# A change to a kernel

A Trainium2 kernel in Tile. Each change is traced through the code before it is run; then its result is given, and at the end why.

## The inputs

From the reference program:

~~~python
D_MODEL = 1024
BATCH = 1
SEQ = 2048
DEPTH = 1
DEC_BATCH = 1
DEC_SEQ = 32
PAST_LEN = 512
CHUNK = 64
WINDOW = 128
WINDOW_CHUNKS = WINDOW // CHUNK
ATTN_WIDTH = D_MODEL // 2
SSM_WIDTH = D_MODEL - ATTN_WIDTH
HEAD_DIM = 64
N_HEADS = ATTN_WIDTH // HEAD_DIM
N_KV_HEADS = 2
GQA_REP = N_HEADS // N_KV_HEADS
SSM_CH = 16
SSM_GROUPS = SSM_WIDTH // SSM_CH
SSM_STATE = 64
D_FF = -(-8 * D_MODEL // (3 * 256)) * 256
ROPE_THETA = 10000.0
EPS = 1e-6
Q_COLS = N_HEADS * HEAD_DIM
KV_COLS = N_KV_HEADS * HEAD_DIM
IN_COLS = Q_COLS + 2 * KV_COLS + SSM_WIDTH
kernel_name = "hybrid_streaming_s5_swa_step"
~~~

The reference program's inputs, by name, type and shape:

~~~text
x_prompt: float32 [1, 2048, 1024]
x_sample: float32 [1, 32, 1024]
cache_k: float32 [1, 1, 128, 2, 64]
cache_v: float32 [1, 1, 128, 2, 64]
state_ssm: float32 [1, 1, 32, 64, 2]
c_prompt: float32 [1, 1024]
c_sample: float32 [1, 1024]
w_ada: float32 [1, 1024, 6144]
b_ada: float32 [1, 6144]
ln1_g: float32 [1, 1024]
w_in: float32 [1, 1024, 1280]
q_norm_g: float32 [1, 64]
k_norm_g: float32 [1, 64]
attn_sinks: float32 [1, 8]
ssm_A_re: float32 [1, 32, 64]
ssm_A_im: float32 [1, 32, 64]
ssm_log_dt: float32 [1, 32]
ssm_B_re: float32 [1, 32, 64, 16]
ssm_B_im: float32 [1, 32, 64, 16]
ssm_C_re: float32 [1, 32, 16, 64]
ssm_C_im: float32 [1, 32, 16, 64]
ssm_D: float32 [1, 512]
ssm_glu_w: float32 [1, 512, 512]
ssm_glu_b: float32 [1, 512]
attn_out_g: float32 [1, 512]
ssm_out_g: float32 [1, 512]
w_out: float32 [1, 1024, 1024]
ln2_g: float32 [1, 1024]
w_gate: float32 [1, 1024, 2816]
w_up: float32 [1, 1024, 2816]
w_down: float32 [1, 2816, 1024]
~~~

## The kernel

This version passes the check below. Parts that the changes do not touch are left out, as marked.

~~~python
import math
from contextlib import ExitStack
import concourse.bass as bass
import concourse.tile as tile
from concourse import mybir
from concourse._compat import with_exitstack
F32 = mybir.dt.float32
F32R = mybir.dt.float32r
I32 = mybir.dt.int32
AF = mybir.ActivationFunctionType
ALU = mybir.AluOpType
AX = mybir.AxisListType
MULT, ADD, SUB = ALU.mult, ALU.add, ALU.subtract
D = 1024
KD = D // 128
SEQ = 2048
DEC = 32
NPT = SEQ // 128
NT = NPT + 1
NTOK = SEQ + DEC
HD = 64
NH = 8
QC = 512
KVC = 128
QKV = QC + 2 * KVC
INC = QKV + 512
FF = 2816
KF = FF // 128
EPS = 1e-6
G = 32
LC = 8
NCH = SEQ // LC
NSC = DEC // LC
# ... lines 34 to 39 stand in the diff
    ctx: ExitStack, tc: tile.TileContext,
    x_prompt, x_sample, cache_k, cache_v, state_ssm, c_prompt, c_sample,
    w_ada, b_ada, ln1_g, w_in, q_norm_g, k_norm_g, attn_sinks,
    ssm_A_re, ssm_A_im, ssm_log_dt, ssm_B_re, ssm_B_im, ssm_C_re, ssm_C_im,
    ssm_D, ssm_glu_w, ssm_glu_b, attn_out_g, ssm_out_g, w_out,
    ln2_g, w_gate, w_up, w_down, c_pack, c_rope,
    y_prompt, y_sample, k_prompt, v_prompt, ssm_prompt, k_sample, v_sample, ssm_sample,
    dbg=None, upto="F",
):
    nc = tc.nc
    V, A, P, PE, SP = nc.vector, nc.scalar, nc.gpsimd, nc.tensor, nc.sync
    dbg = dbg or {}
    def tt(e, out, a, b, op):
        e.tensor_tensor(out, a, b, op=op)
    def ts(e, out, a, s1, s2=None, op0=MULT, op1=ADD):
        if s2 is None:
            e.tensor_scalar(out, a, s1, None, op0=op0)
        else:
            e.tensor_scalar(out, a, s1, s2, op0=op0, op1=op1)
    def stt(out, a, s, b, op0, op1):
        V.scalar_tensor_tensor(out, a, s, b, op0=op0, op1=op1)
    def act(out, a, func=AF.Copy, **kw):
        A.activation(out, a, func, **kw)
    def f(a):
        return a.bitcast(F32)
    def cp(e, out, a):
        if e is A:
            act(out, a)
        else:
            e.tensor_copy(out, a)
    def split(hi, lo, src, eh, el):
        cp(eh, hi, src)
        tt(el, lo, src, f(hi), SUB)
    def mm(out, lhsT, rhs, start, stop):
        PE.matmul(out, lhsT, rhs, start=start, stop=stop)
    def mm3(out, ah, al, bh, bl, start, stop):
        mm(out, ah, bh, start, False)
        mm(out, ah, bl, False, False)
        mm(out, al, bh, False, stop)
    const = ctx.enter_context(tc.tile_pool(name="const", bufs=1))
# ... lines 80 to 87 stand in the diff
    gr_d = dram.tile([2, 5, D], F32, name="gr_d")
    kp_d = dram.tile([16, G, 256], F32, name="kp_d")
    hT_d = dram.tile([len(LATE), 2, 128, KD * 128], F32, name="hT_d")
    cpk = const.tile([128, 514], F32, name="cpk")
    ident = cpk[:, 0:128]
    jrot = cpk[:, 128:256]
# ... lines 94 to 105 stand in the diff
    sh2 = const.tile([128, 8, 2], F32, name="sh2")
    r8 = const.tile([128, G], F32, name="r8")
    zh = const.tile([128, G, 2], F32, name="zh")
    nsink = const.tile([128, 4], F32, name="nsink")
    nsinks = const.tile([128, 2], F32, name="nsinks")
    r2 = const.tile([128, NT], F32, name="r2")
    small = const.tile([16, G], F32, name="small")
    qin = ExitStack()
    pq = qin.enter_context(tc.tile_pool(name="pq", bufs=1, reuse_waits="tile"))
    pqt = qin.enter_context(tc.tile_pool(name="pqt", bufs=1, reuse_waits="tile"))
    ain = ExitStack()
    pqs = ain.enter_context(tc.tile_pool(name="pqs", bufs=2, space=bass.MemoryType.PSUM, reuse_waits="tile"))
    def qbank(nm="qp"):
        return pqs.tile([128, 512], F32, tag="q", name=nm)
    def kbank(nm="kp"):
        return pqs.tile([128, 512], F32, tag="k", name=nm, bufs=1)
    pa = ain.enter_context(tc.tile_pool(name="pa", bufs=1))
    px = ain.enter_context(tc.tile_pool(name="px", bufs=1))
    pst1 = ain.enter_context(tc.tile_pool(name="pst1", bufs=2, space=bass.MemoryType.PSUM))
    psu = ain.enter_context(tc.tile_pool(name="psu", bufs=1, space=bass.MemoryType.PSUM))
    psb = ain.enter_context(tc.tile_pool(name="psb", bufs=1, space=bass.MemoryType.PSUM))
    def bank(shape, dt=F32, nm="bg"):
        return psb.tile(shape, dt, tag="bg", name=nm)
    def abank(shape, dt=F32, nm="ad"):
        return psb.tile(shape, dt, tag="ad", name=nm)
    def tbank(shape, dt=F32, nm="tr"):
        return pst1.tile(shape, dt, tag="tr", name=nm)
    def advance(g, n=1):
        for _ in range(n):
            if next(g, None) is None:
                return
    pp = ain.enter_context(tc.tile_pool(name="pp", bufs=1, reuse_waits="tile"))
    p0 = tc.tile_pool(name="p0", bufs=1, reuse_waits="tile")
    pz = p0.__enter__()
    csl = px.tile([128, D], F32, tag="xg", name="csl", bufs=3)[0:2]
# ... lines 141 to 144 left out
    cth = px.tile([128, D], F32, tag="xg", name="cth", bufs=3)[0:2]
    act(cth, csl, AF.Tanh, scale=0.5)
# ... lines 147 to 172 left out
    def x_load(j):
        if j >= NT:
            return
        x = px.tile([128, D], F32, tag="xg", name="xg", bufs=3)
        if j < NPT:
            SP.dma_start(x, x_prompt[0, j * 128:(j + 1) * 128])
        else:
            P.memset(x, 0.0)
            SP.dma_start(x[0:DEC], x_sample[0])
        xt[j] = x
    def x_steps(p):
        tl = [j for j in (2 * p, 2 * p + 1) if j < NT]
        xs = []
        hs = [px.tile([128, 2, KD, 128], F32R, tag=t, name=t, bufs=2) for t in ("hh", "hl")]
        rs = px.tile([128, 3, 2], F32, tag="rs", name="rs", bufs=2)
# ... lines 188 to 198 left out
    def ada_vectors(i, row, getbank):
        which, half = divmod(i, 2)
        pb = getbank([128, 4, 2], nm="adv")
        for q in range(4):
            mm(pb[:, q], row[:, q * 128:(q + 1) * 128], sel, True, True)
        ks = slice(half * 4, half * 4 + 4)
        if which in (0, 3):
            V.tensor_copy((sh1 if which == 0 else sh2)[:, ks], pb)
        else:
            gv = vecs[:, 0:8] if which == 1 else vecs[:, 8:16]
            stt((sc1 if which == 1 else sc2)[:, ks], pb, 1.0,
                gv[:, ks].unsqueeze(2).to_broadcast([128, 4, 2]), ADD, MULT)
    def ada_first():
# ... lines 212 to 239 stand in the diff
    def ada_blocks(blocks, el):
        todo = [(i, k) for i in blocks for k in range(KD)]
        wfs, whl, acc = {}, {}, {}
        def load(n):
            if n < len(todo):
                i, k = todo[n]
                wf = psx.tile([128, 512], F32, tag="wf", name="adw", bufs=3)
                SP.dma_start(wf, w_ada[0, k * 128:(k + 1) * 128, i * 512:(i + 1) * 512])
                wfs[n] = wf
        def cut(n):
            if n < len(todo):
                wh = psx.tile([128, 512], F32R, tag="wh", name="adh", bufs=2)
                wl = psx.tile([128, 512], F32R, tag="wl", name="adl", bufs=2)
# ... lines 253 to 285 left out
    ek = pa.tile([128, 2, 9, 16], F32, name="ek")
# ... lines 287 to 289 left out
        def tmp(shape, tag, nm, bufs=1):
            return pp.tile(shape, F32, tag=tag, name=nm, bufs=bufs)
# ... lines 292 to 359 left out
        rr = scr()
# ... lines 361 to 403 left out
        for _ in range(3):
# ... lines 405 to 486 left out
        hr, hi = (ehi[:, i, q].unsqueeze(2).to_broadcast([128, 16, 16]) for i in range(2))
# ... lines 488 to 506 left out
        def lb(x, k0, k1, step=1):
# ... lines 508 to 514 left out
        def put(sp, o, w=128):
# ... lines 516 to 534 left out
        kb = bank([16, 4, 128], nm="kb")
# ... lines 536 to 556 left out
        pb = bank([128, 4, 128], nm="pbv")
# ... lines 558 to 563 left out
        for sp, o in ((sh, 768), (sl, 960)):
# ... lines 565 to 586 left out
    xg = x_steps(0)
    bg2 = ssm_background()
    ada_first()
    wuh = pa.tile([128, KD, 512], F32R, name="wuh")
    wul = pa.tile([128, KD, 512], F32R, name="wul")
    for k in range(KD):
        wf = wur[k // 4][:, k % 4]
# ... lines 594 to 600 stand in the diff
        for k in range(KD):
            for h in range(2):
                cs = slice(h * 384, (h + 1) * 384)
                wf = psx.tile([128, 512], F32, tag="wf", name="wqf", bufs=3)[:, 0:384]
                SP.dma_start(wf, w_in[0, k * 128:(k + 1) * 128, cs])
                split(wqh[k][:, cs], wql[k][:, cs], wf, A, V if k % 2 else P)
                yield 1
    gq = pq.tile([128, 2, 128], F32, name="gq")
    for i, gn in enumerate((q_norm_g, k_norm_g)):
# ... lines 610 to 614 left out
    psx = ain.enter_context(tc.tile_pool(name="psx", bufs=1, reuse_waits="tile"))
# ... lines 616 to 620 left out
    def qkv_steps(j, h):
# ... lines 622 to 629 left out
            rb = pqt.tile([128, 512], F32, tag="rb", name="rb")[:, 0:w]
# ... lines 631 to 644 left out
        sq = pqt.tile([128, 640], F32, tag="sq", name="sq")
        act(sq[:, 0:512], qp, AF.Square)
        act(sq[:, 512:640], kp[:, 0:128], AF.Square)
        ms = pqt.tile([128, 3, 10], F32, tag="ms", name="ms")
# ... lines 649 to 655 left out
        SP.dma_start(qkv_d[j * 128:j * 128 + n], o[0:n])
        if j == NPT - 1:
            SP.dma_start(k_prompt[0, 0].rearrange("t h d -> t (h d)"), o[:, 512:640])
            SP.dma_start(v_prompt[0, 0].rearrange("t h d -> t (h d)"), o[:, 640:768])
        if j == NPT:
            SP.dma_start(k_sample[0, 0].rearrange("t h d -> t (h d)"), o[0:n, 512:640])
            SP.dma_start(v_sample[0, 0].rearrange("t h d -> t (h d)"), o[0:n, 640:768])
# ... lines 663 to 669 stand in the diff
        cp(A, us, ub)
        SP.dma_start(u_d[j * 128:j * 128 + n], us[0:n])
    def proj_steps(j):
        h = ht.pop(j)
        if j in LATE:
            for i in range(2):
                SP.dma_start(hT_d[LATE.index(j), i], f(h[i]).rearrange("p k n -> p (k n)"))
# ... lines 677 to 689 left out
    for _ in xg:
        pass
    for p in range((NT + 1) // 2):
        xg = x_steps(p + 1) if 2 * p + 2 < NT else iter(())
# ... lines 694 to 703 left out
        for _ in xg:
            pass
    for _ in bg1:
        pass
    for _ in bg2:
# ... lines 709 to 725 left out
    class Flow:
        def __init__(self, make, n, width, lag):
            self.make, self.n, self.width, self.lag = make, n, width, lag
            self.next, self.live = 0, []
        def step(self, limit=10 ** 6):
            if (self.next < min(self.n, limit) and len(self.live) < self.width
                    and (not self.live or self.live[-1][1] >= self.lag)):
                self.live.append([self.make(self.next), 0, self.next])
                self.next += 1
            for g in list(self.live):
                g[1] += 1
                if next(g[0], None) is None:
                    self.live.remove(g)
            return bool(self.live) or self.next < self.n
        def done(self):
# ... lines 741 to 746 stand in the diff
    def mbank(shape, dt=F32, nm="mb", tag="mb", bufs=2):
        return bs1.tile(shape, dt, tag=tag, name=nm, bufs=bufs)
    gsm = pss.tile([128, NSC, G], F32, name="gsm", bufs=1)
    xf1 = pss.tile([128, 2, G], F32, name="xf1", bufs=1)
    xf2 = pss.tile([128, 2, G], F32, name="xf2", bufs=1)
    GB = 8
    bt_ = {}
    def ssm_batch(b):
# ... lines 755 to 761 stand in the diff
            cp(A, us[:, h].rearrange("c g l h -> c l g h"), ur_.rearrange("c l (g h) -> c l g h", h=16))
# ... lines 763 to 776 stand in the diff
            SP.dma_start(ec[64 * h:64 * h + 64], e_d[g])
        Th, Tl, M1h, M1l, M2h, M2l = (sm[:, 128 * i:128 * i + 128] for i in range(6))
        up = mbank([128, XC], nm="up")
        yield 1
        for b in range(2):
            PE.transpose(up[:, 128 * b:128 * b + 128], us[:, b, gi_].rearrange("c l h -> c (l h)"), ident)
# ... lines 783 to 800 left out
        xs = []
        for i, (e, xf) in enumerate(((P, xf1), (P if g % 2 else V, xf2))):
# ... lines 803 to 805 left out
            xh, xl = part(f"xh{i}"), part(f"xl{i}")
            split(xh, xl, x, A, V)
            xs.append((xh, xl))
        yield 1
        y = mbank([128, XC], nm="y", tag="y")
        mm3(y, Th, Tl, uh, ul, True, False)
# ... lines 812 to 830 stand in the diff
    def ssm_start(g):
# ... lines 832 to 838 stand in the diff
        fd.step()
# ... lines 840 to 927 stand in the diff
                         attn_sinks[0:1].rearrange("o (a b) -> o a b", b=2)[:, :, h].to_broadcast([64, 4]))
        SP.dma_start(nsinks[32 * h:32 * h + 32, :],
# ... lines 930 to 941 stand in the diff
        act(hi, kf.unsqueeze(2).to_broadcast([n, 2, 2, HD]))
        tt(V, ks[0:n, :, 1], kf.unsqueeze(2).to_broadcast([n, 2, 2, HD]), f(hi), SUB)
        kb = bbank([128, 4, 128], F32R, nm="kb")
# ... lines 945 to 966 stand in the diff
                PE.transpose(pt[:, kb, i * 128:(i + 1) * 128], pbuf[:, kv * npair + i, kb * 128:kb * 128 + 128], ident)
# ... lines 968 to 999 stand in the diff
            qb = bbank([128, 4, 128], F32R, nm="qb")
            for i in range(4):
                PE.transpose(qb[:, i, 0:n], qs[0:n, hb * 4 + i], identr[0:n, 0:n])
# ... lines 1003 to 1011 stand in the diff
            vpt = [vprev[0], vcur]
# ... lines 1013 to 1120 stand in the diff
        h2s[sb] = h2
        for pr in range(3 if sb == 3 else 2):
            xs, nt, n, s, c0 = [], 2, 128, 0, pr * 256
            if pr == 2:
                nt, n, s, c0 = 1, DEC, 1, 512
            t0 = 4 * sb + 2 * pr
            for j in range(nt):
                x = ph2.tile([128, D], F32, tag="xf", name="xf", bufs=2)
                SP.dma_start(x[0:n], x1_d[(t0 + j) * 128:(t0 + j) * 128 + n])
                xs.append(x)
            yield 1
# ... lines 1132 to 1170 stand in the diff
    pf2 = ctx.enter_context(tc.tile_pool(name="pf2", bufs=2, reuse_waits="tile"))
    fs1 = ctx.enter_context(tc.tile_pool(name="fs1", bufs=7, space=bass.MemoryType.PSUM, reuse_waits="tile"))
    def fbank(shape, dt=F32, nm="fb"):
# ... lines 1174 to 1180 stand in the diff
        wl = pf2.tile([128, D], F32R, tag="fl", name="fl", bufs=3)
        a, b = src.shape[1:]
        SP.dma_start(wf.rearrange("p (a b) -> p a b", a=a), src)
        split(wh, wl, wf, A, V)
        return wh.rearrange("p (a b) -> p a b", a=a), wl.rearrange("p (a b) -> p a b", a=a)
    def ffn_block(sb):
        last = sb == 3
        ncol = 512 + (DEC if last else 0)
        h2h, h2l = h2s.pop(sb)
        hg = h2_steps(sb + 1, fhbank) if sb < 3 else iter(())
# ... lines 1191 to 1209 left out
        cols = [(128 * i, 0, 128) for i in range(4)]
# ... lines 1211 to 1226 left out
                xr = pf2.tile([128, 512], F32, tag="xr", name="xr")
# ... lines 1228 to 1233 left out
        for _ in hg:
# ... lines 1235 to 1262 left out
def kernel(**inputs):
# ... lines 1264 to 1271 left out
    for name in _INS + ["c_pack", "c_rope"]:
        a = _np.ascontiguousarray(inputs[name] if name in inputs else consts[name])
        arrays[f"in_{name}_dram"] = a
        args.append(nc.dram_tensor(f"in_{name}_dram", a.shape, _mybir.dt.from_np(a.dtype), kind="ExternalInput").ap())
    for i, shape in enumerate(_OUTS):
        args.append(nc.dram_tensor(f"out_{i}_dram", shape, F32, kind="ExternalOutput").ap())
# ... lines 1278 to 1281 left out
~~~

## The check

Each version is built for the chip and then run in the instruction-level simulator with its race detector on. The run must end, and the outputs must be finite and agree with the reference within bounds. A version can fail by a data race, a semaphore race, a deadlock, NaN or inf, wrong values, a read of memory that it has not written, or a refusal by the build. The simulator fills memory that was never written with NaN and refuses most reads of bytes that still belong to an earlier tile. Tile gives a tile its slot at its first write; tiles of one tag take their slots in the order in which the code first writes them, while other ready work may be reordered; a deadlock over slots is found when the kernel is built.

## Change 1, to the kernel above

~~~diff
--- before.py
+++ after.py
@@ -34,6 +34,10 @@
 XC = NCH + 1 + NSC + 1
 SM = 1152
 MAGIC = 12582912.0
+CB = 3
+NATT = 6
+ASTART = 0
+CWS = 2
 LATE = [0, 1, 2, 3, 4, 5]
 @with_exitstack
 def hybrid_kernel(
@@ -80,8 +84,8 @@
     dram = ctx.enter_context(tc.tile_pool(name="dram", bufs=1, space=bass.MemoryType.DRAM))
     qkv_d = dram.tile([NTOK, QKV], F32, name="qkv_d")
     u_d = dram.tile([NTOK, 512], F32, name="u_d")
-    g_d = dram.tile([NTOK, 512], F32, name="g_d")
-    att_d = dram.tile([NTOK, 512], F32, name="att_d")
+    gt_d = dram.tile([512, LC, NCH], F32, name="gt_d")
+    gs_d = dram.tile([DEC, 512], F32, name="gs_d")
     x1_d = dram.tile([NTOK, D], F32, name="x1_d")
     sm_d = dram.tile([G, 128, SM], F32, name="sm_d")
     e_d = dram.tile([G, HD, 2, XC], F32, name="e_d")
@@ -94,12 +98,16 @@
     sel = cpk[0:5, 256:258]
     selb = [cpk[0:5, 258 + 128 * s:386 + 128 * s] for s in range(2)]
     identr = const.tile([128, 128], F32R, name="identr")
-    mhalf = const.tile([128, 1], F32, name="mhalf")
+    cols = const.tile([128, 8], F32, name="cols")
+    mhalf, ones, epsv = cols[:, 0:1], cols[:, 2:4], cols[:, 4:6]
     V.memset(mhalf, -0.5)
+    V.memset(ones, 1.0)
+    V.memset(epsv[:, 0:1], EPS)
+    V.memset(epsv[:, 1:2], 4.0 * EPS)
     def rpow(out, ss, n, eps, scr):
         ts(P, scr, ss, 1.0 / n, eps)
         tt(P, out, scr, mhalf[0:scr.shape[0]].to_broadcast(list(scr.shape)), ALU.pow)
-    vecs = const.tile([128, 24], F32, name="vecs")
+    vecs = const.tile([128, 28], F32, name="vecs")
     sc1 = const.tile([128, 8, 2], F32, name="sc1")
     sh1 = const.tile([128, 8, 2], F32, name="sh1")
     sc2 = const.tile([128, 8, 2], F32, name="sc2")
@@ -212,28 +220,33 @@
         acc = [qbank(), qbank(), kbank()]
         acc.append(psu.tile([128, 512], F32, tag="ub", name="adf"))
         rows = [pz.tile([5, 512], F32, name=f"adr{i}") for i in range(4)]
-        for i in range(4):
-            SP.dma_start(rows[i][4:5], b_ada[0:1, i * 512:(i + 1) * 512])
         for k in range(KD):
+            if k == 3:
+                for i in range(4):
+                    SP.dma_start(rows[i][4:5], b_ada[0:1, i * 512:(i + 1) * 512])
+            if k == 7:
+                x_load(0)
+                x_load(1)
+                advance(xg)
             for i in (2, 3, 0, 1):
                 wf = wq_tile("wqh" if k % 2 else "wql", 2 * (k // 2 % 2) * 2 + i, F32)[:, 0:512]
                 wh = pz.tile([128, 512], F32R, tag="adfh", name="adfh", bufs=2)
                 wl = pz.tile([128, 512], F32R, tag="adfl", name="adfl", bufs=2)
                 SP.dma_start(wf, w_ada[0, k * 128:(k + 1) * 128, i * 512:(i + 1) * 512])
-                split(wh, wl, wf, A, P if i == 1 else V)
+                split(wh, wl, wf, A, V)
                 mm(acc[i], cst[:, k], wh, k == 0, False)
                 mm(acc[i], cst[:, k], wl, False, k == KD - 1)
-        x_load(0)
-        x_load(1)
-        vrow = pz.tile([24, 128], F32, name="vrow")
+        vrow = pz.tile([28, 128], F32, name="vrow")
         SP.dma_start(vrow[0:8], ln1_g[0].rearrange("(k p) -> k p", p=128))
         SP.dma_start(vrow[8:16], ln2_g[0].rearrange("(k p) -> k p", p=128))
         SP.dma_start(vrow[16:20], attn_out_g[0].rearrange("(k p) -> k p", p=128))
         SP.dma_start(vrow[20:24], ssm_out_g[0].rearrange("(k p) -> k p", p=128))
-        pv = tbank([128, 24])
-        PE.transpose(pv, vrow, ident[0:24, 0:24])
+        SP.dma_start(vrow[24:28], ssm_glu_b[0].rearrange("(k p) -> k p", p=128))
+        pv = tbank([128, 28])
+        PE.transpose(pv, vrow, ident[0:28, 0:28])
         V.tensor_copy(vecs, pv)
-        advance(xg, 2)
+        ts(V, vecs[:, 24:28], vecs[:, 24:28], 0.5)
+        advance(xg)
         for i in (2, 3, 0, 1):
             V.tensor_copy(rows[i][0:4], acc[i][0:4])
             ada_vectors(i, rows[i], tbank)
@@ -594,7 +607,7 @@
         SP.dma_start(wf, w_in[0, k * 128:(k + 1) * 128, QKV:INC])
         split(wuh[:, k], wul[:, k], wf, A, V if k % 2 else P)
         advance(xg)
-        advance(bg2)
+    advance(bg2, 8)
     wqh, wql = ([wq_tile(t, k) for k in range(KD)] for t in ("wqh", "wql"))
     x_load(2)
     def wq_steps():
@@ -663,7 +676,7 @@
         yield 1
     def u_steps(j, h):
         n = 128 if j < NPT else DEC
-        ub = psu.tile([128, 512], F32, tag="ub", name="ub")
+        ub = qbank() if j in LATE else psu.tile([128, 512], F32, tag="ub", name="ub")
         yield from product(ub, h, [wuh[:, k] for k in range(KD)], [wul[:, k] for k in range(KD)], 0, 512)
         yield 1
         us = psx.tile([128, 512], F32, tag="us", name="us")
@@ -741,6 +754,8 @@
             return min([g[2] for g in self.live], default=self.next)
     pqs = qin.enter_context(tc.tile_pool(name="pqs", bufs=1, space=bass.MemoryType.PSUM, reuse_waits="tile"))
     pdh = qin.enter_context(tc.tile_pool(name="pdh", bufs=2, reuse_waits="tile"))
+    ptop = ExitStack()
+    pat = ptop.enter_context(tc.tile_pool(name="pat", bufs=1, reuse_waits="tile", side="right"))
     sin = ExitStack()
     pss = sin.enter_context(tc.tile_pool(name="pss", bufs=4, reuse_waits="tile", side="right"))
     bs1 = sin.enter_context(tc.tile_pool(name="bs1", bufs=1, space=bass.MemoryType.PSUM, reuse_waits="tile", side="right"))
@@ -755,7 +770,6 @@
         c0 = slice(128 * b, 128 * b + 128)
         us = pss.tile([128, 2, GB, LC, 16], F32, tag="us", name="us", bufs=2)
         uss = pss.tile([6, GB, LC, 16], F32, tag="uss", name="uss", bufs=2)
-        go = pss.tile([128, 2, LC, 128], F32, tag="go", name="go", bufs=2)
         for h in range(2):
             ur_ = pss.tile([128, LC, 128], F32, tag="ur", name="ur", bufs=2)
             SP.dma_start(ur_, u_d[h * 1024:(h + 1) * 1024, c0].rearrange("(c l) d -> c l d", l=LC))
@@ -763,14 +777,14 @@
         usr = pss.tile([128, LC, 128], F32, tag="ur", name="usr", bufs=2)[0:6]
         V.memset(usr, 0.0)
         SP.dma_start(usr[1:5], u_d[SEQ:NTOK, c0].rearrange("(c l) d -> c l d", l=LC))
-        P.tensor_copy(uss.rearrange("c g l h -> c l g h"), usr.rearrange("c l (g h) -> c l g h", h=16))
-        bt_[b] = (us, uss, go)
+        cp(A, uss.rearrange("c g l h -> c l g h"), usr.rearrange("c l (g h) -> c l g h", h=16))
+        bt_[b] = (us, uss)
     def part(t, dt=F32R):
         return pss.tile([128, XC], dt, tag=t, name=t)
     def ssm_group(g):
         b_, gi_ = divmod(g, GB)
-        us, uss, go = bt_[b_]
-        sm = pss.tile([128, SM], F32R, tag="sm", name="sm", bufs=3)
+        us, uss = bt_[b_]
+        sm = pss.tile([128, SM], F32R, tag="sm", name="sm", bufs=4)
         SP.dma_start(f(sm), sm_d[g])
         ec = pss.tile([128, 2, XC], F32, tag="ec", name="ec")
         for h in range(2):
@@ -812,19 +826,9 @@
         mm3(y, M1h, M1l, *xs[0], False, False)
         mm3(y, M2h, M2l, *xs[1], False, True)
         g2 = t
-        act(g2, y, AF.Square, scale=math.sqrt(0.044715))
-        stt(g2, g2, 1.0, y, ADD, MULT)
-        act(g2, g2, AF.Tanh, scale=math.sqrt(2.0 / math.pi))
-        stt(g2, g2, 1.0, y, ADD, MULT)
-        yield 1
-        gp = mbank([128, 2, 128], nm="gp")
-        for b in range(2):
-            PE.transpose(gp[:, b], g2[:, 128 * b:128 * b + 128], ident)
-        cp(A, go[:, :, :, 16 * gi_:16 * gi_ + 16], gp.rearrange("p b (l h) -> p b l h", l=LC))
-        if gi_ == GB - 1:
-            for h in range(2):
-                SP.dma_start(g_d[h * 1024:(h + 1) * 1024, 128 * b_:128 * b_ + 128].rearrange("(c l) d -> c l d", l=LC),
-                             go[:, h])
+        act(g2, y, AF.Gelu_apprx_tanh)
+        yield 1
+        SP.dma_start(gt_d[16 * g:16 * g + 16].rearrange("h l c -> l h c"), g2[:, 0:256])
         P.tensor_copy(gsm[:, :, g], g2[:, 257:261])
         yield 1
     ssm_batch(0)
@@ -832,7 +836,7 @@
         if g % GB == 2 and g // GB < 3:
             ssm_batch(g // GB + 1)
         return ssm_group(g)
-    fm = Flow(ssm_start, G, 5, 1)
+    fm = Flow(ssm_start, G, 6, 1)
     fd = Flow(deferred, len(LATE), 1, 0)
     fm.step()
     while fm.step() and fd.step():
@@ -840,88 +844,16 @@
     while fd.step():
         pass
     qin.close()
-    cw = ExitStack()
-    pcw = cw.enter_context(tc.tile_pool(name="pcw", bufs=1, reuse_waits="tile"))
-    pct = tc.tile_pool(name="pct", bufs=2, reuse_waits="tile")
-    pcs = pct.__enter__()
-    woh = [pcw.tile([128, D], F32R, name=f"woh{k}") for k in range(KD)]
-    wol = [pcw.tile([128, D], F32R, name=f"wol{k}") for k in range(KD)]
-    glh = pcw.tile([128, 4, 512], F32R, name="glh")
-    gll = pcw.tile([128, 4, 512], F32R, name="gll")
-    glb = pcw.tile([128, 512], F32, name="glb")
-    SP.dma_start(glb, ssm_glu_b[0:1, :].to_broadcast([128, 512]))
-    def gate_rows(which, pool, tmp, getbank):
-        gb = pool.tile([128, 2, D], F32, name=f"gb{which}")
-        grow = tmp.tile([5, D], F32, name=f"grow{which}", bufs=1)
-        SP.dma_start(grow, gr_d[which])
-        for s in range(2):
-            for h in range(2):
-                b = getbank([128, 512])
-                mm(b, selb[s], grow[:, h * 512:(h + 1) * 512], True, True)
-                cp(A, gb[:, s, h * 512:(h + 1) * 512], b)
-        return gb
-    g1b = gate_rows(0, pcw, pcs, mbank)
-    def c_weights():
-        yield 1
-        for k in range(4):
-            wf = pcs.tile([128, 512], F32, tag="cwf", name="cwf")
-            SP.dma_start(wf, ssm_glu_w[0, k * 128:(k + 1) * 128])
-            split(glh[:, k], gll[:, k], wf, A, V)
-            yield 1
-        for k in range(KD):
-            for h in range(2):
-                hs_ = slice(h * 512, (h + 1) * 512)
-                wf = pcs.tile([128, 512], F32, tag="cwf", name="cwf")
-                SP.dma_start(wf, w_out[0, k * 128:(k + 1) * 128, hs_])
-                act(woh[k][:, hs_], wf, scale=vecs[:, 16 + k:17 + k])
-                stt(wol[k][:, hs_], wf, vecs[:, 16 + k:17 + k], f(woh[k][:, hs_]), MULT, SUB)
-            yield 1
-    cg = c_weights()
-    n = 0
-    while fm.step():
-        n += 1
-        if n % 3:
-            advance(cg)
-    for _ in cg:
-        pass
-    gsp = mbank([128, 128], nm="gsp")
-    PE.transpose(gsp, gsm.rearrange("p c g -> p (c g)"), ident)
-    gss = pcs.tile([128, 128], F32, name="gss", bufs=1)
-    V.tensor_copy(gss, gsp)
-    for c in range(NSC):
-        SP.dma_start(g_d[SEQ + LC * c:SEQ + LC * c + LC].rearrange("l (g h) -> g l h", h=16),
-                     gss[32 * c:32 * c + 32].rearrange("g (l h) -> g l h", l=LC))
-    fp = mbank([128, 64], nm="fp")
-    mm(fp, ident, xf1.rearrange("p s g -> p (s g)"), True, False)
-    mm(fp, jrot, xf2.rearrange("p s g -> p (s g)"), False, True)
-    fsb = pcs.tile([128, 64], F32, name="fsb", bufs=1)
-    V.tensor_copy(fsb, fp)
-    fp2 = mbank([64, 128], nm="fp2")
-    PE.transpose(fp2, fsb, ident)
-    fin = pcs.tile([64, HD, 2], F32, name="fin", bufs=1)
-    V.tensor_copy(fin.rearrange("g p t -> g t p"), fp2.rearrange("g (t p) -> g t p", t=2))
-    SP.dma_start(ssm_prompt[0, 0], fin[0:32])
-    SP.dma_start(ssm_sample[0, 0], fin[32:64])
-    pct.__exit__(None, None, None)
-    sin.close()
-    if upto == "B":
-        cw.close()
-        return
-    cin = ExitStack()
-    pc1 = cin.enter_context(tc.tile_pool(name="pc1", bufs=1, reuse_waits="tile"))
-    pc2 = cin.enter_context(tc.tile_pool(name="pc2", bufs=2, reuse_waits="tile"))
-    cs1 = cin.enter_context(tc.tile_pool(name="cs1", bufs=2, space=bass.MemoryType.PSUM, reuse_waits="tile"))
-    def cbank(shape, dt=F32, nm="cb"):
-        return cs1.tile(shape, dt, tag="cb", name=nm, bufs=4)
-    bbank = cbank
-    def obank(shape, dt=F32, nm="co"):
-        return cs1.tile(shape, dt, tag="co", name=nm, bufs=1)
     bin_ = ExitStack()
-    pb_ = bin_.enter_context(tc.tile_pool(name="pb", bufs=1, reuse_waits="tile", side="right"))
-    pb2 = bin_.enter_context(tc.tile_pool(name="pb2", bufs=2, reuse_waits="tile", side="right"))
-    as2 = bin_.enter_context(tc.tile_pool(name="as2", bufs=1, space=bass.MemoryType.PSUM, reuse_waits="tile", side="right"))
-    def vbank():
-        return as2.tile([128, 2, 256], F32, tag="ops", name="ops")
+    pb_ = bin_.enter_context(tc.tile_pool(name="pb", bufs=1, reuse_waits="tile"))
+    pb2 = bin_.enter_context(tc.tile_pool(name="pb2", bufs=2, reuse_waits="tile"))
+    as2 = bin_.enter_context(tc.tile_pool(name="as2", bufs=2, space=bass.MemoryType.PSUM, reuse_waits="tile"))
+    turn, CBANK = [0], []
+    def bbank(shape, dt=F32, nm="ab"):
+        turn[0] += 1
+        if CBANK and turn[0] % 3:
+            return CBANK[0](shape, dt, nm)
+        return as2.tile(shape, dt, tag="ab", name=nm)
     for h in range(4):
         if h < 2:
             SP.dma_start(nsink[64 * h:64 * h + 64, :],
@@ -930,12 +862,9 @@
                      attn_sinks[0:1].rearrange("o (a b) -> o a b", b=4)[:, :, h].to_broadcast([32, 2]))
     ts(V, nsink, nsink, -1.0)
     ts(V, nsinks, nsinks, -1.0)
-    kts = pb_.tile([128, 4, 160], F32R, name="kts")
     pe_ = [pb_.tile([128, 4, 256], F32, name=f"pbuf{o}") for o in range(2)]
-    psm = pb_.tile([128, 2, 256], F32, name="psm")
     P.memset(pe_[0][:, :, 192:256], 0.0)
     P.memset(pe_[1][:, :, 0:64], 0.0)
-    P.memset(psm[:, :, 160:256], 0.0)
     def kv_split(kf, vf, dst, n):
         ks = pb2.tile([128, 2, 2, 2, HD], F32R, tag="ks", name="ks", bufs=1)
         hi = ks[0:n, :, 0]
@@ -945,22 +874,28 @@
         for i in range(4):
             PE.transpose(kb[:, i, 0:n], ks[0:n, i // 2, i % 2].rearrange("t a d -> t (a d)"), identr[0:n, 0:n])
         cp(A, dst, f(kb[:, :, 0:n]))
-        vs = pb2.tile([128, 2, 128], F32R, tag="vs", name="vs", bufs=4)
-        split(vs[0:n, :, 0:64], vs[0:n, :, 64:128], vf, A, P)
+        vs = pb2.tile([128, 2, 2, 2, HD], F32R, tag="vs", name="vs", bufs=4)
+        hi = vs[0:n, :, 0]
+        act(hi, vf.unsqueeze(2).to_broadcast([n, 2, 2, HD]))
+        tt(P, vs[0:n, :, 1], vf.unsqueeze(2).to_broadcast([n, 2, 2, HD]), f(hi), SUB)
         return vs
-    def softmax(sp, pbuf, lo, hi, m, ns):
-        st_ = pb2.tile([128, 5, 4], F32, tag="st", name="st")
-        nm, sm_, ek = st_[:, 0, 0:m], st_[:, 1, 0:m], st_[:, 2, 0:m]
-        V.tensor_reduce(nm, sp[:, 0:m, lo:hi], AX.X, ALU.max, negate=True)
+    def softmax(sp, pbuf, lo, hi, ns):
+        m = sum(x.shape[1] for x in sp)
+        mk = m // len(sp)
+        st_ = pb2.tile([128, 3, 4], F32, tag="st", name="st")
+        nm, sm_, ek = (st_[:, i, 0:m] for i in range(3))
+        for kv, x in enumerate(sp):
+            V.tensor_reduce(nm[:, kv * mk:kv * mk + mk], x[:, :, lo:hi], AX.X, ALU.max, negate=True)
         tt(V, nm, nm, ns, ALU.min)
         for i in range(m):
-            act(pbuf[:, i, lo:hi], sp[:, i, lo:hi], AF.Exp, bias=nm[:, i:i + 1], accum_out=sm_[:, i:i + 1])
+            act(pbuf[:, i, lo:hi], sp[i // mk][:, i % mk, lo:hi], AF.Exp, bias=nm[:, i:i + 1], accum_out=sm_[:, i:i + 1])
         tt(V, ek, nm, ns, SUB)
         act(ek, ek, AF.Exp)
         tt(V, sm_, sm_, ek, ADD)
         V.reciprocal(sm_, sm_)
         tt(P, pbuf[:, 0:m, lo:hi], pbuf[:, 0:m, lo:hi], sm_.unsqueeze(2).to_broadcast([128, m, hi - lo]), MULT)
-    def pv_part(pbuf, vlist, kbs, npair, ncol, ob, kv):
+    def p_split(pbuf, kbs, npair, kv):
+        nc_ = npair * 128
         pt = bbank([128, 2, 256], nm="pt")
         for i in range(npair):
             for kb in kbs:
@@ -968,32 +903,35 @@
         th = pb2.tile([128, 2, 256], F32R, tag="th", name="th")
         tl = pb2.tile([128, 2, 256], F32R, tag="tl", name="tl")
         k0, k1 = kbs[0], kbs[-1] + 1
-        split(th[:, k0:k1, 0:ncol], tl[:, k0:k1, 0:ncol], pt[:, k0:k1, 0:ncol], A, V)
-        n = 2 * len(kbs)
-        c = 0
-        for kb in kbs:
-            kn = vlist[kb][1]
-            for x in (th, tl):
-                mm(ob[:, kv, 0:ncol], vlist[kb][0][0:kn, kv], x[0:kn, kb, 0:ncol], c == 0, c == n - 1)
-                c += 1
-    def att_out(osb, n, row0):
-        at = pb2.tile([128, NH, HD], F32, tag="at", name="at")
-        for hb in range(2):
-            tb_ = bbank([128, 4, 128], nm="ob")
-            for i in range(4):
-                PE.transpose(tb_[0:n, i], osb[:, hb * 4 + i, 0:n], ident)
-            V.tensor_reduce(at[0:n, hb * 4:hb * 4 + 4], tb_[0:n].rearrange("t h (a d) -> t h d a", a=2), AX.X, ADD)
-        SP.dma_start(att_d[row0:row0 + n], at[0:n].rearrange("t h d -> t (h d)"))
+        split(th[:, k0:k1, 0:nc_], tl[:, k0:k1, 0:nc_], pt[:, k0:k1, 0:nc_], A, V)
+        return th, tl
+    def p_values(parts, vlist, kbs, npair, out):
+        w = npair * 128
+        ob = bbank([128, 2 * w], nm="ob")
+        n = 3 * len(kbs)
+        for kv in range(2):
+            th, tl = parts[kv]
+            c = 0
+            for kb in kbs:
+                vs, kn = vlist[kb]
+                vh, vl = (vs[0:kn, kv, i].rearrange("t a d -> t (a d)") for i in range(2))
+                for a, b in ((vh, th), (vl, th), (vh, tl)):
+                    mm(ob[:, kv * w:kv * w + w], a, b[0:kn, kb, 0:w], c == 0, c == n - 1)
+                    c += 1
+        obv = ob.rearrange("p (m x q) -> p m x q", m=4, x=2)
+        for x in range(2):
+            cp(V if x else A, out[64 * x:64 * x + 64], obv[64 * x:64 * x + 64, :, x])
     vprev = [None, None]
+    atts = {}
     def attention_tile(j):
         n = 128 if j < NPT else DEC
-        qkv = pb2.tile([128, QKV], F32, tag="qkv", name="qkv")
+        qkv = pb2.tile([128, QKV], F32, tag="qkv", name="qkv", bufs=1)
         SP.dma_start(qkv[0:n], qkv_d[j * 128:j * 128 + n])
         yield 1
         qs = pb2.tile([128, NH, 128], F32R, tag="qs", name="qs", bufs=1)
         qv = qkv[0:n, 0:512].rearrange("p (h d) -> p h d", d=HD)
         split(qs[0:n, :, 0:64], qs[0:n, :, 64:128], qv, A, P)
-        qt = pb2.tile([128, NH * 128], F32R, tag="qt", name="qt")
+        qt = pb2.tile([128, NH * 128], F32R, tag="qt", name="qt", bufs=1)
         qw = n // 2 if j < NPT else n
         qtv = qt[:, 0:NH * n].rearrange("p (o h q) -> p h o q", h=NH, q=qw)
         for hb in range(2):
@@ -1003,9 +941,10 @@
             cp(V if hb else A, qtv[:, hb * 4:hb * 4 + 4], f(qb[:, :, 0:n]).rearrange("p h (o q) -> p h o q", q=qw))
         kf = qkv[0:n, 512:640].rearrange("p (h d) -> p h d", d=HD)
         vf = qkv[0:n, 640:768].rearrange("p (h d) -> p h d", d=HD)
-        osb = pb2.tile([128, NH, 128], F32, tag="osb", name="osb")
+        kt = pb2.tile([128, 4, 256], F32R, tag="kt", name="kt")
+        att = pat.tile([128, 4, 128], F32, tag="att", name="att", bufs=NATT)
+        atts[j] = att
         if j < NPT:
-            kt = pb2.tile([128, 4, 256], F32R, tag="kt", name="kt")
             vcur = kv_split(kf, vf, kt[:, :, 128:256], n)
             if j:
                 V.tensor_copy(kt[:, :, 0:128], f(vprev[1][:, :, 128:256]))
@@ -1013,108 +952,217 @@
             vprev[0], vprev[1] = vcur, kt
             yield 1
             vlist = [(vpt[0], 128), (vcur, 128)]
+            kbs = (0, 1) if j else (1,)
             for o in range(2):
                 lo, hi = (64 * o, 192 + 64 * o) if j else (128, 192 + 64 * o)
-                sp = as2.tile([128, 4, 256], F32, tag="s", name="s")
+                sp = [bbank([128, 2, 256], nm="s") for _ in range(2)]
                 for pr in range(4):
                     for x in range(2):
-                        mm(sp[:, pr, lo:hi], qt[:, 512 * o + 128 * pr:512 * o + 128 * pr + 128],
+                        mm(sp[pr // 2][:, pr % 2, lo:hi], qt[:, 512 * o + 128 * pr:512 * o + 128 * pr + 128],
                            kt[:, (pr // 2) * 2 + x, lo:hi], x == 0, x == 1)
-                softmax(sp, pe_[o], lo, hi, 4, nsink)
+                softmax(sp, pe_[o], lo, hi, nsink)
                 yield 1
             for o in range(2):
-                ob = vbank()
+                parts = []
                 for kv in range(2):
-                    pv_part(pe_[o], vlist, (0, 1) if j else (1,), 2, 256, ob, kv)
+                    parts.append(p_split(pe_[o], kbs, 2, kv))
                     yield 1
-                cp(A, osb[:, :, 64 * o:64 * o + 64], ob.rearrange("p k (h q) -> p (k h) q", q=64))
+                p_values(parts, vlist, kbs, 2, att[:, :, 64 * o:64 * o + 64])
         else:
             ckv = pb2.tile([128, 2, 128], F32, tag="ckv", name="ckv", bufs=1)
             SP.dma_start(ckv[:, 0], cache_k[0, 0].rearrange("t h d -> t (h d)"))
             SP.dma_start(ckv[:, 1], cache_v[0, 0].rearrange("t h d -> t (h d)"))
             vc = kv_split(ckv[:, 0].rearrange("p (h d) -> p h d", d=HD), ckv[:, 1].rearrange("p (h d) -> p h d", d=HD),
-                          kts[:, :, 0:128], 128)
-            vo = kv_split(kf, vf, kts[:, :, 128:160], n)
-            sp = as2.tile([128, 4, 256], F32, tag="s", name="s")
+                          kt[:, :, 0:128], 128)
+            vo = kv_split(kf, vf, kt[:, :, 128:160], n)
+            sp = bbank([128, 2, 256], nm="s")
             for kv in range(2):
                 for x in range(2):
-                    mm(sp[:, kv, 0:160], qt[:, 128 * kv:128 * kv + 128], kts[:, kv * 2 + x], x == 0, x == 1)
-            softmax(sp, psm, 0, 160, 2, nsinks)
-            yield 1
-            ob = vbank()
-            for kv in range(2):
-                pv_part(psm, [(vc, 128), (vo, DEC)], (0, 1), 1, 128, ob, kv)
-            yield 1
-            cp(V, osb[:, :, 0:DEC], ob[:, :, 0:128].rearrange("p k (h q) -> p k h q", q=DEC))
-        att_out(osb, n, j * 128)
-        yield 1
-    mparts = {}
-    def c_prep(j):
-        n = 128 if j < NPT else DEC
-        r0 = j * 128
-        gn = pc2.tile([128, 512], F32, tag="gn", name="gn")
-        mg = pc2.tile([128, D], F32, tag="mg", name="mg")
-        if n < 128:
-            V.memset(gn, 0.0)
-            V.memset(mg, 0.0)
-        SP.dma_start(gn[0:n], g_d[r0:r0 + n])
-        SP.dma_start(mg[0:n, 0:512], att_d[r0:r0 + n])
-        yield 1
-        gb = cbank([128, 4, 128])
+                    mm(sp[:, kv, 0:160], qt[:, 128 * kv:128 * kv + 128], kt[:, kv * 2 + x, 0:160], x == 0, x == 1)
+            P.memset(pe_[0][:, 0:2, 160:192], 0.0)
+            softmax([sp], pe_[0], 0, 160, nsinks)
+            yield 1
+            parts = [p_split(pe_[0], (0, 1), 1, kv) for kv in range(2)]
+            yield 1
+            p_values(parts, [(vc, 128), (vo, DEC)], (0, 1), 1, att[:, :, 0:DEC])
+        yield 1
+    fa = Flow(attention_tile, NT, 2, 5)
+    n = 0
+    while fm.step():
+        n += 1
+        if n > ASTART:
+            fa.step(NATT)
+    gsp = mbank([128, 128], nm="gsp")
+    PE.transpose(gsp, gsm.rearrange("p c g -> p (c g)"), ident)
+    gss = pss.tile([128, 128], F32, name="gss", bufs=1)
+    V.tensor_copy(gss, gsp)
+    for c in range(NSC):
+        SP.dma_start(gs_d[LC * c:LC * c + LC].rearrange("l (g h) -> g l h", h=16),
+                     gss[32 * c:32 * c + 32].rearrange("g (l h) -> g l h", l=LC))
+    fp = mbank([128, 64], nm="fp")
+    mm(fp, ident, xf1.rearrange("p s g -> p (s g)"), True, False)
+    mm(fp, jrot, xf2.rearrange("p s g -> p (s g)"), False, True)
+    fsb = pss.tile([128, 64], F32, name="fsb", bufs=1)
+    V.tensor_copy(fsb, fp)
+    fp2 = mbank([64, 128], nm="fp2")
+    PE.transpose(fp2, fsb, ident)
+    fin = pss.tile([64, HD, 2], F32, name="fin", bufs=1)
+    V.tensor_copy(fin.rearrange("g p t -> g t p"), fp2.rearrange("g (t p) -> g t p", t=2))
+    SP.dma_start(ssm_prompt[0, 0], fin[0:32])
+    SP.dma_start(ssm_sample[0, 0], fin[32:64])
+    sin.close()
+    if upto == "B":
+        bin_.close()
+        ptop.close()
+        return
+    cin = ExitStack()
+    pcw = cin.enter_context(tc.tile_pool(name="pcw", bufs=1, reuse_waits="tile", side="right"))
+    pc2 = cin.enter_context(tc.tile_pool(name="pc2", bufs=2, reuse_waits="tile", side="right"))
+    cs1 = cin.enter_context(tc.tile_pool(name="cs1", bufs=1, space=bass.MemoryType.PSUM, reuse_waits="tile", side="right"))
+    def cbank(shape, dt=F32, nm="cb"):
+        return cs1.tile(shape, dt, tag="cb", name=nm, bufs=CB)
+    def obank(shape, dt=F32, nm="co"):
+        return cs1.tile(shape, dt, tag="co", name=nm, bufs=6 - CB)
+    CBANK.append(cbank)
+    glh = pcw.tile([128, 4, 512], F32R, name="glh")
+    gll = pcw.tile([128, 4, 512], F32R, name="gll")
+    woh = [pcw.tile([128, D], F32R, name=f"woh{k}") for k in range(KD)]
+    wol = [pcw.tile([128, D], F32R, name=f"wol{k}") for k in range(KD)]
+    def stage(nm):
+        return pc2.tile([128, 512], F32, tag="tc", name=nm)
+    def gate_rows(which, samples, pool, tmp, getbank):
+        gb = pool.tile([128, len(samples), D], F32, tag=f"gb{which}", name=f"gb{which}", bufs=1)
+        for h in range(2):
+            grow = tmp(f"grow{which}")[0:5]
+            SP.dma_start(grow, gr_d[which, :, h * 512:(h + 1) * 512])
+            for i, s in enumerate(samples):
+                b = getbank([128, 512])
+                mm(b, selb[s], grow, True, True)
+                cp(A, gb[:, i, h * 512:(h + 1) * 512], b)
+        return gb
+    def c_weights():
         for k in range(4):
-            PE.transpose(gb[:, k], gn[:, k * 128:(k + 1) * 128], ident)
-        gh = pc2.tile([128, 4, 128], F32R, tag="gh", name="gh", bufs=1)
-        gl = pc2.tile([128, 4, 128], F32R, tag="gl", name="gl", bufs=1)
-        act(gh, gb, scale=0.5)
-        stt(gl, gb, 0.5, f(gh), MULT, SUB)
-        yield 1
-        z = cbank([128, 512])
-        for k in range(4):
-            mm3(z, gh[:, k], gl[:, k], glh[:, k], gll[:, k], k == 0, k == 3)
-        zs = pc2.tile([128, 512], F32, tag="zs", name="zs", bufs=1)
-        tt(V, zs, z, glb, ADD)
-        act(zs, zs, AF.Tanh, scale=0.5)
-        rs = pc2.tile([128, 6], F32, tag="rsc", name="rsc")
-        jk = pc2.tile([128, 512], F32, tag="jkd", name="jkc", bufs=1)
+            wf = stage("cwf")
+            SP.dma_start(wf, ssm_glu_w[0, k * 128:(k + 1) * 128])
+            split(glh[:, k], gll[:, k], wf, A, V)
+            yield 1
+        for k in range(KD):
+            for h in range(2):
+                hs_ = slice(h * 512, (h + 1) * 512)
+                wf = stage("cwf")
+                SP.dma_start(wf, w_out[0, k * 128:(k + 1) * 128, hs_])
+                act(woh[k][:, hs_], wf, scale=vecs[:, 16 + k:17 + k])
+                stt(wol[k][:, hs_], wf, vecs[:, 16 + k:17 + k], f(woh[k][:, hs_]), MULT, SUB)
+            yield 1
+    g1b = [None]
+    graw, ssm = {}, {}
+    def g_load(b):
+        g = pc2.tile([128, 4, LC, 64], F32, tag="gr", name="gr", bufs=1)
+        if b < 4:
+            for k in range(4):
+                SP.dma_start(g[:, k], gt_d[128 * k:128 * k + 128, :, 64 * b:64 * b + 64])
+        else:
+            gn = stage("gn")[0:DEC]
+            SP.dma_start(gn, gs_d)
+            gb = cbank([128, 4, DEC])
+            for k in range(4):
+                PE.transpose(gb[:, k], gn[:, k * 128:(k + 1) * 128], ident[0:DEC, 0:DEC])
+            V.tensor_copy(g[:, :, :, 0:NSC], gb.rearrange("p k (c l) -> p k l c", l=LC))
+        graw[b] = g
+    def c_prep(u):
+        b, h = divmod(u, 2)
+        if u == 0:
+            g_load(0)
+        n = 256 if u < 8 else DEC
+        nch = n // LC
+        g = graw[b][:, :, :, nch * h:nch * h + nch].rearrange("p k l c -> p k c l")
+        yield 1
+        def cl(x):
+            return x.rearrange("p k (c l) -> p k c l", l=LC)
+        gh = pc2.tile([128, 4, 256], F32R, tag="gh", name="gh", bufs=1)
+        gl = pc2.tile([128, 4, 256], F32R, tag="gl", name="gl", bufs=1)
         for i in range(2):
-            if i:
-                stt(mg[:, 512:1024], zs, 1.0, gn, ADD, MULT)
-            act(jk, mg[:, 512 * i:512 * i + 512], AF.Square, accum_out=rs[:, i:i + 1])
-            rpow(rs[:, 2 + i:3 + i], rs[:, i:i + 1], 512, EPS * (16.0 if i else 1.0), rs[:, 4 + i:5 + i])
-            act(mg[:, 512 * i:512 * i + 512], mg[:, 512 * i:512 * i + 512], scale=rs[:, 2 + i:3 + i])
-        yield 1
-        mh = pc2.tile([128, KD, 128], F32R, tag="mh", name="mh")
-        ml = pc2.tile([128, KD, 128], F32R, tag="ml", name="ml")
-        mparts[j] = (mh, ml)
+            ks = slice(2 * i, 2 * i + 2)
+            split(cl(gh[:, ks, 0:n]), cl(gl[:, ks, 0:n]), g[:, ks], A, V)
+        yield 1
+        mh = pc2.tile([128, 4, 256], F32R, tag="mh", name="mh")
+        ml = pc2.tile([128, 4, 256], F32R, tag="ml", name="ml")
+        sq = pc2.tile([128, 4, 256], F32, tag="sq", name="sq", bufs=1)
         for i in range(2):
-            tb_ = cbank([128, 4, 128])
-            for k in range(4):
-                PE.transpose(tb_[:, k], mg[:, (4 * i + k) * 128:(4 * i + k + 1) * 128], ident)
-            split(mh[:, 4 * i:4 * i + 4], ml[:, 4 * i:4 * i + 4], tb_, A, V)
-            yield 1
+            ms = slice(2 * i, 2 * i + 2)
+            zb = cbank([128, 2, 256])
+            z = pc2.tile([128, 2, 256], F32, tag="z", name="z")
+            for m in range(2):
+                o = 256 * i + 128 * m
+                for k in range(4):
+                    mm3(zb[:, m, 0:n], glh[:, k, o:o + 128], gll[:, k, o:o + 128], gh[:, k, 0:n], gl[:, k, 0:n],
+                        k == 0, k == 3)
+                yield 1
+                act(z[:, m, 0:n], zb[:, m, 0:n], AF.Tanh, scale=0.5, bias=vecs[:, 24 + 2 * i + m:25 + 2 * i + m])
+                zv = z[:, m, 0:n].rearrange("p (c l) -> p c l", l=LC)
+                stt(zv, zv, 1.0, g[:, 2 * i + m], ADD, MULT)
+            tt(P, sq[:, ms, 0:n], z[:, :, 0:n], z[:, :, 0:n], MULT)
+            split(mh[:, ms, 0:n], ml[:, ms, 0:n], z[:, :, 0:n], A, V)
+        ss = pc2.tile([128, 256], F32, tag="ss", name="ss")
+        V.tensor_reduce(ss[:, 0:n], sq[:, :, 0:n].rearrange("p k n -> p n k"), AX.X, ADD)
+        ssm[u] = (mh, ml, ss)
+        if h or u == 8:
+            if b < 4:
+                g_load(b + 1)
+        yield 1
     def c_out(j):
         n = 128 if j < NPT else DEC
         s = 0 if j < NPT else 1
         r0 = j * 128
-        mh, ml = mparts.pop(j)
-        x = pc2.tile([128, D], F32, tag="xc", name="xc")
-        SP.dma_start(x[0:n], x_prompt[0, r0:r0 + n] if s == 0 else x_sample[0])
-        rs = pc2.tile([128, 3], F32, tag="rso", name="rso")
+        c0 = 128 * (j % 2)
+        if j in (0, NPT):
+            g1b[0] = gate_rows(0, [s], pcw, stage, cbank)
+        mh, ml, ss = ssm[j // 2]
+        att = atts.pop(j)[:, :, 0:n]
+        xs = []
         for h in range(2):
-            o = obank([128, 512])
+            x = pc2.tile([128, 512], F32, tag="xc", name="xc")[0:n]
+            SP.dma_start(x, (x_prompt[0, r0:r0 + n] if s == 0 else x_sample[0])[:, h * 512:(h + 1) * 512])
+            xs.append(x)
+        ah = pc2.tile([128, 4, 128], F32R, tag="ah", name="ah")
+        al = pc2.tile([128, 4, 128], F32R, tag="al", name="al")
+        split(ah[:, :, 0:n], al[:, :, 0:n], att, A, V)
+        sq = pc2.tile([128, 4, 256], F32, tag="sq", name="sqa", bufs=1)[:, :, 0:n]
+        tt(P, sq, att, att, MULT)
+        sa = pc2.tile([128, 128], F32, tag="sa", name="sa")
+        V.tensor_reduce(sa[:, 0:n], sq.rearrange("p k n -> p n k"), AX.X, ADD)
+        yield 1
+        rs = pc2.tile([128, 8], F32, tag="rso", name="rso")
+        rr = rs[:, 0:2]
+        for h in range(2):
             hs_ = slice(h * 512, (h + 1) * 512)
-            for k in range(KD):
-                mm3(o, mh[:, k], ml[:, k], woh[k][:, hs_], wol[k][:, hs_], k == 0, k == KD - 1)
+            oa = obank([128, 512])
+            os_ = obank([128, 512])
+            for k in range(4):
+                mm3(oa[0:n], ah[:, k, 0:n], al[:, k, 0:n], woh[k][:, hs_], wol[k][:, hs_], k == 0, k == 3)
                 if k % 2:
                     yield 1
-            t = pc2.tile([128, 512], F32, tag="tc", name="tc", bufs=1)
-            tt(V, t[0:n], o[0:n], g1b[0:n, s, hs_], MULT)
-            tt(P, x[0:n, hs_], x[0:n, hs_], t[0:n], ADD)
-            jk = pc2.tile([128, 512], F32, tag="jkd", name="jkd", bufs=1)
-            act(jk[0:n], x[0:n, hs_], AF.Square, accum_out=rs[0:n, h:h + 1])
-        SP.dma_start(x1_d[r0:r0 + n], x[0:n])
-        tt(V, rs[0:n, 0:1], rs[0:n, 0:1], rs[0:n, 1:2], ADD)
-        rpow(r2[0:n, j:j + 1], rs[0:n, 0:1], D, EPS, rs[0:n, 2:3])
+            if h == 0:
+                rb = cbank([128, 2, 2], nm="rb")
+                mm(rb[0:n, 0], sa[:, 0:n], ones, True, True)
+                mm(rb[0:n, 1], ss[:, c0:c0 + n], ones, True, True)
+                stt(rs[0:n, 2:4], rb[0:n, :, 0], 1.0 / 512, epsv[0:n], MULT, ADD)
+                tt(P, rr[0:n], rs[0:n, 2:4], mhalf[0:n].to_broadcast([n, 2]), ALU.pow)
+            for k in range(4):
+                mm3(os_[0:n], mh[:, k, c0:c0 + n], ml[:, k, c0:c0 + n], woh[4 + k][:, hs_], wol[4 + k][:, hs_],
+                    k == 0, k == 3)
+                if k % 2:
+                    yield 1
+            t = stage("t")
+            act(t[0:n], oa[0:n], scale=rr[0:n, 0:1])
+            stt(t[0:n], os_[0:n], rr[0:n, 1:2], t[0:n], MULT, ADD)
+            tt(P, t[0:n], t[0:n], g1b[0][0:n, 0, hs_], MULT)
+            x = xs[h]
+            tt(P, x, x, t[0:n], ADD)
+            act(t[0:n], x, AF.Square, accum_out=rs[0:n, 4 + h:5 + h])
+            SP.dma_start(x1_d[r0:r0 + n, hs_], x)
+        tt(V, rs[0:n, 6:7], rs[0:n, 4:5], rs[0:n, 5:6], ADD)
+        rpow(r2[0:n, j:j + 1], rs[0:n, 6:7], D, EPS, rs[0:n, 7:8])
         yield 1
     def h2_steps(sb, getbank):
         h2 = [ph2.tile([128, KD, 544], F32R, tag=t, name=t) for t in ("h2h", "h2l")]
@@ -1132,39 +1180,41 @@
             hs = [h[:, :, c0:c0 + n * nt].rearrange("p k (j n) -> p j k n", j=nt) for h in h2]
             yield from norm_steps(xs, r2[:, t0:t0 + nt], s, hs, n, sc2, sh2, getbank, ph2)
     h2s = {}
-    fa = Flow(attention_tile, NT, 2, 5)
-    fp = Flow(c_prep, NT, 1, 0)
+    cg = c_weights()
+    fp = Flow(c_prep, 9, 1, 0)
     fc = Flow(c_out, NT, 1, 0)
-    while fa.step():
-        fp.step(fa.done())
-        for _ in range(2):
-            fc.step(fp.done() - 1)
+    def out_step():
+        return fc.step(min(fa.done(), 2 * fp.done()))
+    nw = 0
+    while fa.step(fc.done() + NATT):
+        for _ in range(CWS):
+            nw += 1
+            advance(cg)
+        if nw > 4:
+            fp.step(fc.done() // 2 + 2)
+        if nw > 12:
+            for _ in range(3):
+                out_step()
+    for _ in cg:
+        pass
     bin_.close()
-    ph2 = ctx.enter_context(tc.tile_pool(name="ph2", bufs=1, reuse_waits="tile", side="right"))
-    hin = ExitStack()
-    hs1 = hin.enter_context(tc.tile_pool(name="hs1", bufs=2, space=bass.MemoryType.PSUM, reuse_waits="tile", side="right"))
-    def hbank(shape, dt=F32, nm="ch"):
-        return hs1.tile(shape, dt, tag="ch", name=nm)
-    hg = h2_steps(0, hbank)
+    ph2 = ctx.enter_context(tc.tile_pool(name="ph2", bufs=1, reuse_waits="tile"))
+    hg = h2_steps(0, cbank)
     while True:
-        more = fp.step()
+        fp.step(fc.done() // 2 + 2)
+        more = False
         for _ in range(3):
-            more = fc.step(fp.done() - 1 if more else NT) or more
+            more = out_step() or more
         if fc.done() > 3:
             advance(hg)
         if not more:
             break
     for _ in hg:
         pass
-    if "att" in dbg:
-        SP.dma_start(dbg["att"], att_d)
-        SP.dma_start(dbg["g"], g_d)
-        SP.dma_start(dbg["qkv"], qkv_d)
     if "x1" in dbg:
         SP.dma_start(dbg["x1"], x1_d)
-    hin.close()
     cin.close()
-    cw.close()
+    ptop.close()
     if upto == "C":
         return
     pf1 = ctx.enter_context(tc.tile_pool(name="pf1", bufs=1, reuse_waits="tile"))
@@ -1174,7 +1224,7 @@
         return fs1.tile(shape, dt, tag="fb", name=nm)
     def fhbank(shape, dt=F32, nm="fhb"):
         return fs1.tile(shape, dt, tag="fhb", name=nm, bufs=1)
-    g2b = gate_rows(1, pf1, pf1, fbank)
+    g2b = gate_rows(1, [0, 1], pf1, lambda nm: pf2.tile([128, 512], F32, tag="xr", name=nm), fbank)
     def weight(src):
         wf = pf2.tile([128, D], F32, tag="ff", name="ff", bufs=3)
         wh = pf2.tile([128, D], F32R, tag="fh", name="fh", bufs=4)
~~~

### Trace

1. Hunks in order.
- Constants: CB=3, NATT=6, ASTART=0, CWS=2.
- DRAM: `g_d`, `att_d` become `gt_d` [512,8,256] and `gs_d` [32,512].
- Const: `cols` holds `mhalf`, `ones`, `epsv`; `vecs` grows to 28 columns.
- `ada_first`: bias rows at k==3, `x_load` and one `advance(xg)` at k==7, `vrow` gets the GLU bias. `bg2` moves out of its loop.
- `u_steps`: late tiles use tag "q".
- `pat` pool (right); `go` removed, `sm` bufs 4; Gelu table; `g2` stored to `gt_d`; flow width 6.
- Attention runs beside the SSM, in banks "ab" (2) and later "cb"; values come out transposed in `att`.
- Phase C: channel-major GLU, `c_out` with deferred norms, tags "cb" 3, "co" 3; h2 uses `cbank`; `gate_rows` takes a sample list.

2. Constants. `epsv` is EPS and 4·EPS. Before, `g2` was 2·gelu and `(zs+1)*gn` four times the true value, hence 16·EPS. Now `act(g2, y, AF.Gelu_apprx_tanh)` gives gelu once and `stt(zv, zv, 1.0, g..., ADD, MULT)` twice the value, so 4·EPS matches. The GLU argument loses its 0.5, and the bias is halved by `ts(V, vecs[:, 24:28], ..., 0.5)`, right for `AF.Tanh, scale=0.5`.

3. Early order. Does anything read `rows[i][4:5]` before k==3? The reader is `ada_vectors`, after the k loop. `x_load(0)` precedes the first `advance(xg)`. The steps inside `x_steps` are partly left out; the total of two advances before the scale vectors is kept.

4. `gt_d` store. `g2` partitions are (l h). The destination is "h l c -> l h c", [8,16,256] in l,h order; the source is [128,256]. Element order agrees: 32768 each. Would the builder refuse unequal ranks? Printed lines do not show a rank rule, and the Trainium skill does not say. The SBUF side steps partitions in dim 0 only, as the Trainium skill's DMA page requires. This remains a small risk.

5. `gt_d` load. b=0: channels 128k.., chunks 0..63; u=0 takes chunks 0..31, u=1 chunks 32..63; u=7 takes 32..63 of b=3; u=8 takes NSC=4 from `gs_d`, row 8c+l, matched by "p k (c l) -> p k l c". `g_load(b+1)` follows the last read of `g` in the same generator, so bufs=1 holds.

6. Attention layout. `vh` is [kn,128] with d duplicated, giving partition 64x+d. `ob` columns are kv·256 + i·128 + x·64 + q, so m=2kv+i and head 2m+x. `out[64x:64x+64] = obv[64x.., :, x]` puts head 2m+x, d at channel 128m+64x+d, which `woh[k]` expects. Samples: w=128, 8 heads of 32 columns, "(m x q)" gives q=32. `ob` is at most 512 fp32, one bank.

7. Sample probabilities. Transposes read columns 0..255 of `pe_[0]`. `softmax` writes 0..160, `P.memset(pe_[0][:, 0:2, 160:192], 0.0)` the next part, and 192..256 stays zero because o=0 never exceeds 192. Tile 16 reaches this in its step 2, which is step 7 of tile 15, while tile 15 reads `pe_[0]` in steps 5 and 6. Closed. For ordinary tiles, softmax o=0 of j+1 is step 3, j's step 8; also after.

8. Rings in attention. `qkv` is used in steps 1 and 2, next user at step 6. `qt` is used in steps 2..4, next at step 7. `kt` with two slots holds j and j-1. `vs` with four: tile 15 needs vs 14 and 15; `vc` and `vo` take the slots of 12 and 13. Each "ab" or "cb" use closes before a yield, and `sp` needs two slots at once, which exist.

9. `att`, six slots: `fa.step(fc.done() + NATT)` admits j only when `c_out(j-6)` is traced. Before phase C, `fa.step(NATT)` stops at six. First writes for 15 and 16 come at 15's steps 7 and 9, so order holds.

10. Slot deadlock question: tag "sq", bufs=1, is shared by `c_prep` (two yields between first write and reduce) and `c_out`. `c_out(j)` may write `sqa` inside that window, so it waits for `c_prep(u)`'s reduce, later in code. Does that reduce need anything behind `sqa`? The second `zb` is first written in the same step as the first `sq` write, before the yield, so no later "cb" tile such as `rb` stands before it. `z` belongs to `c_prep` alone. `ss`, `mh`, `ml` have two slots, and `fp.step(fc.done() // 2 + 2)` starts u only when both outputs of u-2 are traced. `sqa` itself is written and read in one step. No cycle.

11. Other phase C rings. "xc" holds two halves; "tc" tiles are consumed within a step. `oa`, `os_` take two of three "co" slots. `rb` writes two disjoint column pairs, each a complete group, so the second start's bit clear harms nothing. All Pool operands are SBUF.

12. Weights before use: `c_weights` has twelve steps; `nw > 4` is first true at 6, after four GLU steps; `nw > 12` at 14, after all. `g1b` is built at j=0 and 16. `c_out` is bounded by `min(fa.done(), 2 * fp.done())`; at the end that is min(17,18), so j=16 runs. The last loop ends through `out_step`.

13. PSUM. SSM phase: bs1 "mb" 2, "v1" 1, "v2" 1 and "y" 2, as2 2. Phase C: 2+3+3=8 banks. After `bin_.close()`, six. Right-side pools close in stack order: sin, then cin above pat, then ptop.

14. SBUF in phase C, bytes. Const about 3680. pb 8192. pb2: 2048+8192+128+8192+3072+4096+4096+8192+1024=39040. pat 12288. pcw 16384+65536+4096=86016. pc2: 4096+8192+8192+16384+4096+4096+2048+4096+8192+1024+64=60480. Sum 209696 against about 208 KiB: about 3100 free. `ph2` later replaces 47232 with 34816+8192 plus scratch in lines left out; about 7400 remains for it. The SSM right side changes by -16384+4608+12288 plus about 1.3 KB of small tiles; its full total cannot be formed.

15. `gate_rows(1, [0, 1], ...)` yields [128,2,D] as before; the staging tile is [128,512] sliced to 5 rows and consumed by two matmuls. The local `cols` in `ffn_block` does not touch `mhalf`.

16. Weighing. No certain fault was met. Residual risks are space in the unformed totals, the unequal DMA ranks, and the Gelu table's agreement. The riskiest new access is the shared "sq" slot, closed by the second `zb = cbank([128, 2, 256])` being written before the yield. The forecast is a pass.

Verdict before the run: it passes the check (chance of passing: 78 in 100).

### Result

The version passed the check.

## Why change 1 passed

A near version read memory that it had not written, or went out of bounds:

~~~text
RuntimeError: Attempt to read data for sbuf tensor glh_6645 (id: 1168) accessed memory that's potentially conflicting with
  - us_5375 (line 770, id: 962)
~~~

From that version to this one:

~~~diff
--- before.py
+++ after.py
@@ -38,4 +38,5 @@
 NATT = 6
 ASTART = 0
+CWS = 2
 LATE = [0, 1, 2, 3, 4, 5]
 @with_exitstack
@@ -1185,9 +1186,14 @@
     def out_step():
         return fc.step(min(fa.done(), 2 * fp.done()))
+    nw = 0
     while fa.step(fc.done() + NATT):
-        advance(cg)
-        fp.step(fc.done() // 2 + 2)
-        for _ in range(3):
-            out_step()
+        for _ in range(CWS):
+            nw += 1
+            advance(cg)
+        if nw > 4:
+            fp.step(fc.done() // 2 + 2)
+        if nw > 12:
+            for _ in range(3):
+                out_step()
     for _ in cg:
         pass
~~~

The order in which `c_weights` and `c_prep` are traced is the place that could break. Each `c_prep` unit reads all four slices `glh[:, k]` in its third step, while `c_weights` writes one slice per advance. The rule comes from the checker: most reads of bytes still belonging to an earlier tile are refused, a matmul's read of its weights among them, and Tile cannot order a read after a write that the code issues later.

The near version advanced `cg` once per trip and called `fp.step` at once. Trip 1 wrote slice 0 and ran `g_load`. Trip 2 wrote slice 1 and ran the gh/gl split. Trip 3 wrote slice 2, then traced `mm3` for k = 0 to 3. Slice 3 was due only on trip 4, so its bytes likely still belonged to the SSM tile `us`, as the message says: a read of `glh_6645` conflicting with `us_5375`. The message names the tiles but not the slice.

Here `CWS = 2` and `if nw > 4` give `nw` 2, 4, 6. `c_prep` starts on trip 3, after six advances, with all four slices written. The twelfth advance completes `woh` and `wol` on trip 6, and `if nw > 12` first lets `out_step` be called on trip 7, at `nw` 14; its limit of `2 * fp.done()` then holds `c_out` back until the first `c_prep` unit is done. If the loop ends sooner, `for _ in cg` drains the rest before the later loop.

On a chip. No chip run of this version is shown, and a pass in the simulator leaves that open.

The trace in hindsight. The forecast was right. Step 12 decided it: twelve weight steps, the gate for `fp.step` first open at 6 and the one for `out_step` at 14. Step 16 ranked the shared "sq" slot as riskiest, although the near version broke on the weight order that step 12 had already closed. The pass settles for the checker the doubts on unequal DMA ranks, the unformed space totals and the Gelu table's agreement. Steps 3 and 14 rested partly on left-out lines, in `x_steps` and the `ph2` scratch; step 4 left the builder's rank rule open.

To carry over. When weight preparation and its consumer are interleaved as generators, count advances by hand and check that every slice the consumer's first matmul step reads has been written earlier in trace order, not just the slice of that trip.
